# A change to a kernel

A Trainium2 kernel in Tile. Each change is traced through the code before it is run; then its result is given, and at the end why.

## The inputs

From the reference program:

~~~python
D_MODEL = 1024
BATCH = 1
SEQ = 256
DEPTH = 2
GRID_W = 64
CTX_LEN = 256
CHUNK = 128
Q_BLOCK = 128
EPS = 1e-6
ROPE_BASE = 10000.0
ML_HEADS = 4
ML_DQK = D_MODEL // (2 * ML_HEADS)
ML_DV = D_MODEL // (2 * ML_HEADS)
RET_HEADS = 4
RET_DQK = D_MODEL // (2 * RET_HEADS)
RET_DV = D_MODEL // (2 * RET_HEADS)
DA_HEADS = 8
DA_DHEAD = D_MODEL // (2 * DA_HEADS)
DA_DV = 2 * DA_DHEAD
N_GROUPS = 4
EXPERTS_PER_GROUP = 8
N_EXPERTS = N_GROUPS * EXPERTS_PER_GROUP
TOP_K = 2
D_EXPERT = D_MODEL // 2
MOE_BLOCK = 256
N_EVEN = (DEPTH + 1) // 2
N_ODD = DEPTH // 2
EVEN_SPLITS = (ML_HEADS * ML_DQK, ML_HEADS * ML_DQK, ML_HEADS * ML_DV, ML_HEADS * ML_DV,
               2 * ML_HEADS, 2 * ML_HEADS,
               RET_HEADS * RET_DQK, RET_HEADS * RET_DQK, RET_HEADS * RET_DV, RET_HEADS * RET_DV)
EVEN_IN = sum(EVEN_SPLITS)
EVEN_SPLIT_IDX = tuple(int(s) for s in np.cumsum(EVEN_SPLITS)[:-1])
EVEN_MIX_W = ML_HEADS * ML_DV + RET_HEADS * RET_DV
F32 = jnp.float32
~~~

The reference program's inputs, by name, type and shape:

~~~text
x: float32 [1, 256, 1024]
c: float32 [1, 1024]
ctx: float32 [1, 256, 1024]
c_ctx: float32 [1024]
w_mod: float32 [2, 1024, 6144]
b_mod: float32 [2, 6144]
norm1_g: float32 [2, 1024]
norm2_g: float32 [2, 1024]
w_in_even: float32 [1, 1024, 4112]
ml_gate_b: float32 [1, 2, 2, 4]
ml_norm_g: float32 [1, 4, 128]
ret_log_decay: float32 [1, 2, 4]
ret_norm_g: float32 [1, 4, 128]
w_out_even: float32 [1, 1024, 1024]
w_in_odd: float32 [1, 1024, 3072]
da_lambda: float32 [1, 4, 64]
da_norm_g: float32 [1, 8, 128]
w_out_odd: float32 [1, 1024, 1024]
router_g_w: float32 [2, 1024, 4]
router_g_b: float32 [2, 4]
router_e_w: float32 [2, 1024, 32]
router_e_b: float32 [2, 32]
w1: float32 [2, 32, 1024, 512]
w3: float32 [2, 32, 1024, 512]
w2: float32 [2, 32, 512, 1024]
final_norm_g: float32 [1024]
~~~

## The kernel

This version passes the check below. Parts that the changes do not touch are left out, as marked.

~~~python
import itertools
import math
from contextlib import ExitStack
import numpy as np
import concourse.bass as bass
import concourse.tile as tile
from concourse import mybir
from concourse._compat import with_exitstack
F32 = mybir.dt.float32
F32R = mybir.dt.float32r
BF16 = mybir.dt.bfloat16
I32 = mybir.dt.int32
# ... lines 13 to 19 left out
CAP = 64
NEXP = 32
LAM_INIT = 0.8 - 0.6 * math.exp(-0.3)
def _tables():
# ... lines 24 to 28 left out
    cols["iota"] = np.broadcast_to(np.arange(1, CAP + 1, dtype=f), (128, CAP))
# ... lines 30 to 55 left out
    off, at = {}, 0
# ... lines 57 to 63 left out
def tile_backbone(ctx, tc, x, c, ctx_in, c_ctx, w_mod, b_mod, norm1_g, norm2_g, w_in_even, ml_gate_b,
# ... lines 65 to 72 left out
        if DBG is not None and name in DBG:
            nc.sync.dma_start(DBG[name], ap)
    def open_pool(name, bufs=1, side="left", space=None):
# ... lines 76 to 79 left out
    slots, once = [0, 0, 0], []
    keep = open_pool("keep")
# ... lines 82 to 261 left out
        for half in range(2):
# ... lines 263 to 287 left out
        for half in range(2):
# ... lines 289 to 350 left out
        nt = t1 - t0
# ... lines 352 to 372 left out
    class Router:
# ... lines 374 to 405 left out
        def part(self, i0, tiles, banks, m2, rows, pool, pp, lgp, vh, vl, acc):
            m, q = len(tiles), 1 if tiles[0] < 2 else 0
            last = i0 + m == self.nt
# ... lines 409 to 419 left out
            if last:
# ... lines 421 to 426 left out
            for half in range(2):
                hs = slice(512 * half, 512 * half + 512)
                for i, j in enumerate(tiles):
# ... lines 430 to 433 left out
                    end = last and half and i == m - 1
# ... lines 435 to 462 left out
                    v = self.v[:, i] if last else pool.tile([128, 8, 128], F32, tag="vk", bufs=1, name="vk")
# ... lines 464 to 469 left out
                    if not last:
                        self.low(i0 + i, v)
            def filler(src):
                if last:
# ... lines 474 to 510 left out
        def finish(self, rk, idle):
            nt, selb, eg, e = self.nt, self.selb, self.eg, self.e
            for i in range(nt):
                for q in range(i):
                    mm(rk[:, i, :], lhsT=ones_b.to_broadcast([128, 128]), rhs=selb[:, q, :], start=(q == 0), stop=False)
                mm(rk[:, i, :], lhsT=stri_b, rhs=selb[:, i, :], start=(i == 0), stop=True)
            for i in range(nt):
                mm(rk[:, nt, :], lhsT=ones_b.to_broadcast([128, 128]), rhs=selb[:, i, :], start=(i == 0), stop=(i == nt - 1))
            gst, post, got = gs[:, 0:nt], pos[:, 0:nt], go[:, 0:nt]
            V.scalar_tensor_tensor(post, rk[:, 0:nt, :], 1.0, selb[:, 0:nt], op0=ALU.add, op1=ALU.mult)
            for i in range(nt):
                busy(idle, pos[:, i, :], 208)
            def st(name):
                return keep.tile([128, nt], F32, tag=f"r_{name}", name=name)
            def gates():
                V.tensor_scalar(ovf, rk[:, nt, :], CAP + 0.5, None, op0=ALU.is_ge)
                g1, g2 = st("g1"), st("g2")
                V.tensor_reduce(g1, eg, axis=AX.X, op=ALU.add)
                V.scalar_tensor_tensor(g1, e, 1.0, g1, op0=ALU.add, op1=ALU.mult)
                V.reciprocal(g1, g1)
                V.tensor_tensor(g2, e, g1, op=ALU.mult)
                V.tensor_tensor(gst, gst, g1.unsqueeze(2).to_broadcast([128, nt, 32]), op=ALU.mult)
                for i in range(nt):
                    V.scalar_tensor_tensor(gst[:, i], self.sec[:, i], g2[:, i:i + 1], gst[:, i], op0=ALU.mult, op1=ALU.add)
                V.scalar_tensor_tensor(got, post, CAP + 0.5, gst, op0=ALU.is_ge, op1=ALU.mult)
            self.gates = gates
    def row(vec, q, hl, pool, pp, name):
        r = pool.tile([128, D], F32, tag=name, name=name)
        for half, ps in bcast_row(vec, q, hl, pp, "ps"):
            S.activation(r[:, 512 * half:512 * half + 512], ps, AF.Copy)
        return r
    def moe(l, tiles, rt, ahead):
        nt = len(tiles)
        nT = 128 * nt
        nq = 2 if nt == 4 else 1
        vh, vl = rt.vh, rt.vl
        pool = open_pool(f"moe{l}")
        pp = open_pool(f"moeps{l}", space=PSUM)
        w1v = w1[l].rearrange("e (p k) f -> e p k f", k=8)
        w3v = w3[l].rearrange("e (p k) f -> e p k f", k=8)
        w2v = w2[l].rearrange("e (p k) d -> e p k d", k=4)
        sel, xgs, NTMP = {}, {}, 3
        mpool = [open_pool(f"moea{l}")]
        def space(tag, pool=pool):
            return pool.tile([128, 2048], F32R, tag=tag, name="w0")
        at = state["slot"] % len(slots)
        slots[:] = slots[at:] + slots[:at]
        state["slot"] = 0
        slots.append(lambda: space("ws"))
        once[:] = slots
        del once[[n for n, at in enumerate(once) if at == 0][-1]]
        once.insert(7, lambda: space("xg1"))
        extra = [lambda: space("m", mpool[0]), lambda: space("yhl")]
        once.insert(9, extra.pop(l))
        once.insert(11, extra.pop())
        def prep(eg):
            es = slice(4 * eg, 4 * eg + 4)
            sel[eg] = pool.tile([128, nt, 4, CAP], F32R, tag="Pm", bufs=1, name="Pm")
            xgs[eg] = pool.tile([128, 8, 4 * CAP], F32, tag=f"xg{eg % 2}", bufs=1, name="xg")
            return V.tensor_tensor(sel[eg], iota.unsqueeze(1).unsqueeze(1).to_broadcast([128, nt, 4, CAP]),
                                   pos[:, 0:nt, es].unsqueeze(3).to_broadcast([128, nt, 4, CAP]), op=ALU.is_equal)
        def bank(shape, name):
            return pp.tile(shape, F32, tag="x", bufs=4, name=name)
        def gather(eg, kk):
            Pm, xg = sel[eg], xgs[eg]
            pg = bank([128, 2, 4 * CAP], "ga")
            for r in range(2):
                k = 2 * kk + r
                for i in range(nt):
                    rhs = Pm[:, i].rearrange("p e s -> p (e s)")
                    if eg == 0 and i >= nt - 2:
                        mm(pg[:, r, :], lhsT=rt.v[:, i - nt + 2, k, :], rhs=rhs.bitcast(F32), start=(i == 0), stop=(i == nt - 1))
                        continue
                    mm(pg[:, r, :], lhsT=vh[i][:, k, :], rhs=rhs, start=(i == 0), stop=False)
                    mm(pg[:, r, :], lhsT=vl[i][:, k, :], rhs=rhs, start=False, stop=(i == nt - 1))
            S.activation(xg[:, 2 * kk:2 * kk + 2, :], pg, AF.Copy)
        def gated(p):
            Pg = pool.tile([128, nt, 2, CAP], F32, tag="Pg", name="Pg")
            for i in range(nt):
                for q in range(2):
# ... lines 591 to 601 stand in the diff
            return Gm, gsl
        def scatter(Gm, yhl, half, final=False):
            yh, yl = yhl[:, 0, half], yhl[:, 1, half]
            hs = slice(512 * half, 512 * half + 512)
            for i, j in enumerate(tiles):
                sc = bank([128, 512], "sc")
                mm(sc, lhsT=Gm[:, i, :], rhs=yh, start=True, stop=False)
                mm(sc, lhsT=Gm[:, i, :], rhs=yl, start=False, stop=True)
                if nq == 1:
                    V.tensor_tensor(h[j][:, hs], sc, h[j][:, hs], op=ALU.add)
                    yield
                    continue
                tmp = mpool[0].tile([128, 512], F32, tag="tmp", bufs=NTMP, name="tmp")
                V.tensor_tensor(tmp, sc, m5s[0][:, 1 if j < 2 else 0, hs], op=ALU.mult)
                (V if final and half else G).tensor_tensor(h[j][:, hs], h[j][:, hs], tmp, op=ALU.add)
                if final:
                    square(half, j)
                yield
        def square(half, j):
            junk = pool.tile([128, 512], F32, tag="g", bufs=1, name="junk")
            S.activation(junk, h[j][:, 512 * half:512 * half + 512], AF.Square, accum_out=ssq[:, half, j:j + 1])
        m5s = []
        def start():
            mpool.pop().release()
            mpool.append(open_pool(f"moeb{l}"))
            hl = split_rows(mpool[0], msb2, ("tmp", "tmp"), NTMP)
            m5 = mpool[0].tile([128, nq, D], F32, name="m5")
            m5s.append(m5)
            for q in range(nq):
                for half in range(2):
                    ps = bank([128, 512], "bcps")
                    mm(ps, lhsT=sel2[:, 2 + half, q:q + 1].to_broadcast([128, 128]), rhs=hl, start=True, stop=True)
                    S.activation(m5[:, q, 512 * half:512 * half + 512], ps, AF.Copy)
        srcs = []
        late = 2 if nq == 1 else 0
        for e in range(0, NEXP + late, 2):
            if e < NEXP:
                for q in range(2):
                    for half in range(2):
                        srcs += [(w[e + q, :, 4 * half:4 * half + 4, :], (4, 512)) for w in (w1v, w3v)]
            if late <= e < NEXP:
                for kk in range(2):
                    srcs += [(w2v[e + q - late, :, 2 * kk:2 * kk + 2, :], (2, 1024)) for q in range(2)]
        for half in range(late):
            for kk in range(2):
                srcs.append((w2v[NEXP - 2:NEXP, :, 2 * kk:2 * kk + 2, 512 * half:512 * half + 512].rearrange("e p k d -> p e k d"),
                             (2, 2, 512)))
        loaded = []
        def fetch(n):
            for _ in range(min(n, len(srcs))):
                loaded.append(wslot(*srcs.pop(0)))
        def take():
            if not loaded:
                fetch(1)
            return loaded.pop(0)
        def count_overflow():
            novf = pool.tile([128, 1], F32, tag="novf", bufs=1, name="novf")
            V.tensor_reduce(novf, ovf, axis=AX.X, op=ALU.add)
            novi = pool.tile([128, 1], I32, tag="novi", bufs=1, name="novi")
            V.tensor_copy(novi, novf)
            return nc.values_load(novi[0:1, 0:1], min_val=0, max_val=nT * 2 // (CAP + 1))
        def overflow(n_ov):
            ob = pool.tile([128, nt, 128], F32, tag="Pm", bufs=1, name="ob")[:, :, 0:32]
            km = pool.tile([128, 1], F32, tag="okm", bufs=1, name="okm")
            oh = pool.tile([128, 32], F32, tag="Pg", name="ooh")
            eid = pool.tile([128, 1], I32, tag="oid", bufs=1, name="oid")
            gcol = pool.tile([128, nt], F32, tag="ogc", bufs=1, name="ogc")
            def oslot(src):
                v = mpool[0].tile([128, 512], F32, tag="tmp", bufs=NTMP, name="ow")
                nc.sync.dma_start(v, src)
                return v
            with tc.For_i(0, n_ov, 1):
                V.tensor_tensor(oh, ovf, cost, op=ALU.mult)
                V.tensor_reduce(km, oh, axis=AX.X, op=ALU.max)
                V.tensor_scalar(oh, oh, km, None, op0=ALU.is_equal)
                V.tensor_tensor(ovf, ovf, oh, op=ALU.subtract)
                V.tensor_scalar(km, km, -1.0, float(NEXP), op0=ALU.mult, op1=ALU.add)
                V.tensor_copy(eid, km)
                V.tensor_tensor(ob, go[:, 0:nt, :], oh.unsqueeze(1).to_broadcast([128, nt, 32]), op=ALU.mult)
                V.tensor_reduce(gcol, ob, axis=AX.X, op=ALU.add)
                ev = nc.values_load(eid[0:1, 0:1], engines=(mybir.EngineType.SP,), min_val=0, max_val=NEXP - 1)
                for i, j in enumerate(tiles):
# ... lines 684 to 690 left out
                            T.transpose(pt[:, kk, :], vs[:, 4 * half + kk, :], ident)
                        S.activation(xt[:, 4 * half:4 * half + 4, :], pt, AF.Copy)
                    pa = pp.tile([128, 512], F32, tag="f1", bufs=2, name="opa")
                    pb = pp.tile([128, 512], F32, tag="f1", bufs=2, name="opb")
                    for k in range(8):
                        for wv, ps in ((w1v, pa), (w3v, pb)):
                            w = oslot(wv[bass.ds(ev, 1), :, k, :].squeeze(0))
                            mm(ps, lhsT=xt[:, k, :], rhs=w, start=(k == 0), stop=(k == 7))
                    gg = mpool[0].tile([128, 512], F32, tag="tmp", bufs=NTMP, name="og")
                    S.activation(gg, pa, AF.Silu)
                    V.tensor_tensor(gg, gg, pb, op=ALU.mult)
                    gps = bank([128, 4, 128], "ogt")
                    gv = gg.rearrange("s (p k) -> s k p", k=4)
                    for k in range(4):
                        T.transpose(gps[:, k, :], gv[:, k, :], ident)
                    gT = pool.tile([128, 8, 256], F32, tag="xg1", name="ogT").rearrange("p a b -> p (a b)")[:, 0:512].rearrange("p (a b) -> p a b", a=4)
                    S.activation(gT, gps, AF.Copy)
                    y = [pp.tile([128, 512], F32, tag="y", bufs=2, name="oy") for _ in range(2)]
                    for k in range(4):
                        for half in range(2):
                            w = oslot(w2v[bass.ds(ev, 1), :, k, 512 * half:512 * half + 512].squeeze(0))
                            mm(y[half], lhsT=gT[:, k, :], rhs=w, start=(k == 0), stop=(k == 3))
                    for half in range(2):
                        hs = slice(512 * half, 512 * half + 512)
                        tmp = mpool[0].tile([128, 512], F32, tag="tmp", bufs=NTMP, name="otmp")
                        V.scalar_tensor_tensor(tmp, y[half], gcol[:, i:i + 1], m5s[0][:, cq, hs], op0=ALU.mult, op1=ALU.mult)
                        V.tensor_tensor(h[j][:, hs], h[j][:, hs], tmp, op=ALU.add)
        def pe_order():
            order = tc.manual_schedule(engines={mybir.EngineType.PE})
            order.__enter__()
            return order
        def up(p, q, gg):
            xg = xgs[p // 2]
            o1, o3 = (64, 0) if q == 0 else (0, 64)
            f1 = pp.tile([128, 512], F32, tag="f1", bufs=2, name="f1")
            xsl = slice((2 * (p % 2) + q) * CAP, (2 * (p % 2) + q + 1) * CAP)
            for half in range(2):
                if p == 0 and q == 0 and half:
                    for kk in (2, 3):
                        gather(0, kk)
                    with tc.issue_after(chosen.ins):
                        for i in range(nt - 2, nt):
                            rt.low(i, rt.v[:, i - nt + 2])
                wa, wb = take(), take()
                for kk in range(4):
                    k = 4 * half + kk
                    mm(f1[o1:o1 + 64, :], lhsT=xg[:, k, xsl], rhs=wa[:, kk, :], start=(k == 0), stop=(k == 7),
                       tile_position=(0, o1))
                    mm(f1[o3:o3 + 64, :], lhsT=xg[:, k, xsl], rhs=wb[:, kk, :], start=(k == 0), stop=(k == 7),
                       tile_position=(0, o3))
            S.activation(gg[o3:o3 + 64, :], f1[o1:o1 + 64, :], AF.Silu)
            V.tensor_tensor(gg[o3:o3 + 64, :], gg[o3:o3 + 64, :], f1[o3:o3 + 64, :], op=ALU.mult)
        def turn_hidden(gg, tag):
            gps = bank([128, 4, 128], "gt")
            gv = gg.rearrange("s (p k) -> s k p", k=4)
            for k in range(4):
                T.transpose(gps[:, k, :], gv[:, k, :], ident)
            if tag == "g":
                gT = pool.tile([128, 512], F32, tag="g", name="gT")
            else:
                gT = pool.tile([128, 2048], F32R, tag=tag, name="gT").bitcast(F32)[:, 0:512]
            gT = gT.rearrange("p (a b) -> p a b", a=4)
            S.activation(gT, gps, AF.Copy)
            return gT
        def y_banks():
            return [pp.tile([128, 512], F32, tag="y", bufs=2, name="y") for _ in range(2)]
        def down(gT, y):
            for kk in range(2):
                ws = [take(), take()]
                for half in range(2):
                    for r in range(2):
                        k = 2 * kk + r
                        for q in range(2):
                            mm(y[half][64 * q:64 * q + 64, :], lhsT=gT[:, k, 64 * q:64 * q + 64],
                               rhs=ws[q][:, r, 512 * half:512 * half + 512], start=(k == 0), stop=(k == 3),
                               tile_position=(0, 64 * q))
        def down_part(gT, y, half, kk):
            w = take()
            for r in range(2):
                k = 2 * kk + r
# ... lines 771 to 778 stand in the diff
                S.activation(yh, y[half], AF.Copy, scale=gsl)
                V.scalar_tensor_tensor(yl, y[half], gsl, yh.bitcast(F32), op0=ALU.mult, op1=ALU.subtract)
                return
            t = mpool[0].tile([128, 512], F32, tag="tmp", bufs=NTMP, name="tmp")
            V.scalar_tensor_tensor(t, y[half], gsl, m5s[0][:, 0, 512 * half:512 * half + 512], op0=ALU.mult, op1=ALU.mult)
            S.activation(yh, t, AF.Copy)
            V.tensor_tensor(yl, t, yh.bitcast(F32), op=ALU.subtract)
        order = pe_order()
        fetch(12)
        rt.finish(pp.tile([128, nt + 1, 32], F32, tag="f1", bufs=2, name="rank"), bank([128, 512], "idle"))
        chosen = prep(0)
        with tc.issue_after(chosen.ins):
            rt.gates()
        for kk in range(2):
            gather(0, kk)
        npair = NEXP // 2
        ng = npair // 2
        def run(items):
            for _ in items:
                pass
        def some(n):
            for _ in range(n):
                next(pend, None)
        def rest():
            idle = bank([128, 512], "idle")
            for _ in range(4):
                busy(idle, ident[:, 0:32], 352)
        if nq == 2:
            pend = iter(())
            for p in range(npair):
                eg, pi = p // 2, p % 2
                Pg = gated(p)
                gg = pool.tile([128, 512], F32, tag="g", bufs=1, name="g")
                more = eg < ng - 1
                if pi == 0 and more:
                    prep(eg + 1)
                if p == 1:
                    n_ov = count_overflow()
                for q in range(2):
                    up(p, q, gg)
                if p == 1:
                    start()
                some(nt // 2)
                if more:
                    gather(eg + 1, 2 * pi)
                some(nt - 1)
                gT = turn_hidden(gg, "g")
                some(1)
                if more:
                    gather(eg + 1, 2 * pi + 1)
                run(pend)
                Gm, gsl = spread(Pg)
                y = y_banks()
                down(gT, y)
                if p == npair - 1:
                    rest()
                    ahead()
                yhl = split_y()
                for half in range(2):
                    scaled(y, yhl, gsl, half)
                pend = itertools.chain(*[scatter(Gm, yhl, half, p == npair - 1) for half in range(2)])
        else:
            gg = Pg = None
            for p in range(npair):
                eg, pi = p // 2, p % 2
                more = eg < ng - 1
                before, gates = gg, Pg
                gg = pool.tile([128, 512], F32, tag="g", bufs=1, name="g")
                if pi == 0 and more:
                    prep(eg + 1)
                if p == 1:
                    n_ov = count_overflow()
                up(p, 0, gg)
                if p:
                    gT = turn_hidden(before, "yhl")
                up(p, 1, gg)
# ... lines 855 to 864 stand in the diff
                if more:
                    gather(eg + 1, 2 * pi)
# ... lines 867 to 875 stand in the diff
            for half in range(2):
                for kk in range(2):
                    down_part(gT, y, half, kk)
# ... lines 879 to 884 stand in the diff
        order = pe_order()
        if nq == 1:
            for j in tiles:
                square(0, j)
            run(scatter(Gm, yhl, 1))
            for j in tiles:
                square(1, j)
        else:
            run(pend)
            idle = bank([128, 512], "idle")
            for j in tiles[0:2]:
                busy(idle, h[j][:, 992:1024], 320)
        order.__exit__(None, None, None)
        pp.release()
        mpool.pop().release()
        pool.release()
    def out_proj(W, z, acc, acctag, out, ready=None, filler=None, kept=None, keeps=None):
        banks = [acc.tile([128, 512], F32, tag=acctag, name="oacc") for _ in z]
        for k in range(8):
            while ready is not None and not ready(k):
                yield (next(filler) if filler else 0.0) or 0.5
            hi, lo = kept[k] if kept else W.take()
            if keeps is not None:
                keeps.append((hi, lo))
            for d, (t0, ah, al) in zip(banks, z):
                sl = slice(t0, t0 + 128)
                mm(d, lhsT=ah[:, k, sl], rhs=hi, start=(k == 0), stop=False)
                mm(d, lhsT=ah[:, k, sl], rhs=lo, start=False, stop=False)
                mm(d, lhsT=al[:, k, sl], rhs=hi, start=False, stop=(k == 7))
            if k < 7:
                yield 0.7 * len(banks)
        for at, d in zip(out, banks):
            at.append(d)
        yield 0.7 * len(banks)
    dk_scale = 128.0 ** -0.5
    NS, NC0, NE0, NC1 = 10, 5, 2, 4
    wsp = open_pool("wsplit")
    rowp = open_pool("rows0")
    accp = open_pool("acc0", bufs=4, space=PSUM)
    pp = open_pool("ps0", bufs=3, space=PSUM)
    mpp = open_pool("mp0", bufs=1, space=PSUM)
    pool = open_pool("p0", side="right")
    modp = open_pool("modp", side="right")
    def s2k(name):
        return pool.tile([128, 512], F32, tag="s2k", bufs=NS, name=name)
    sh0 = modp.tile([128, 2, 8], F32, name="sh0")
    a10 = modp.tile([128, 2, 8], F32, name="a10")
    def t8(tag, name):
        return pool.tile([128, 4, 512], F32, tag="q8" + tag, name=name)
    sel4 = modp.tile([128, 4], F32, name="sel4")
    idv = ident.rearrange("p (v s q) -> p v s q", v=2, s=2)
    V.tensor_tensor(sel4.rearrange("p (v q) -> p v q", v=2), idv[:, :, 0, 0:2], idv[:, :, 1, 0:2], op=ALU.add)
    junk = [t8("a", "nt_a").rearrange("p (j a) b -> p j (a b)", j=2)[:, j, :] for j in range(2)]
    src = norm_tokens(modp, junk, modp.tile([128, 4, 128], F32, name="dg"), pp, "ps")
    we = w_in_even[0]
    W = Weights(wsp, by_columns(we, (0, 512, 1024, 1536, 2064, 2576, 3088, 3600)))
    def space0(kk):
        return pool.tile([128, 4, 512], F32, tag=("q8e", "q8f", "AT", "q8b", "q8c", "q8d")[kk % 6], name="wm")
    wq = [mod_load(0, space0)]
    prow = modp.tile([128, 2, 512], F32, tag="gm", bufs=2, name="prow")[0:48, 0, 0:128]
    nc.sync.dma_start(prow[0:16, :], norm1_g.rearrange("l (k p) -> (l k) p", p=128))
    nc.sync.dma_start(prow[16:20, :], ml_norm_g[0])
    nc.sync.dma_start(prow[20:24, :], ret_norm_g[0])
    nc.sync.dma_start(prow[24:32, :], da_norm_g[0])
    nc.sync.dma_start(prow[32:48, :], b_mod[0, 0:2 * D].rearrange("(k p) -> k p", p=128))
    W.load(1)
    wq += [mod_load(1, space0), mod_load(2, space0)]
    W.load(1)
    uh, ul = split_tokens()
    def norm_columns():
        pt = pp.tile([128, 48], F32, tag="ps", name="pct")
        T.transpose(pt, prow, ident[0:48, 0:48])
        V.tensor_copy(pcol, pt)
        V.tensor_scalar(pcol[:, 40:48], pcol[:, 40:48], 1.0, None, op0=ALU.add)
    def quarter(qd):
        two = [next(src) for _ in range(2)]
        if qd == 0:
            norm_columns()
        mod_quarter(qd, wq[qd], mpp, "mp", pp, sel4, sh0, a10)
        if qd == 0:
# ... lines 965 to 1011 left out
    def gates():
# ... lines 1013 to 1058 left out
        done.add("gates")
# ... lines 1060 to 1079 left out
    def ml_head(hh):
        yield 0.0, 0.0, "gates"
# ... lines 1082 to 1085 left out
        for d in range(2):
# ... lines 1087 to 1099 left out
            run = None
            for n, j in enumerate(order[d]):
                if run is None:
                    V.tensor_scalar(dm[:, j:j + 1], dm[:, j:j + 1], 0.0, None, op0=ALU.max)
                    V.tensor_scalar(bm[:, j:j + 1], bm[:, j:j + 1], 0.0, None, op0=ALU.max)
                else:
                    V.tensor_tensor(dm[:, j:j + 1], dm[:, j:j + 1], run, op=ALU.max)
                    if n < 3:
                        V.tensor_tensor(bm[:, j:j + 1], bm[:, j:j + 1], run, op=ALU.max)
                run = bm[:, j:j + 1]
# ... lines 1110 to 1324 left out
    def gate_task():
        yield 0.0, 0.0, "mk"
        yield from gates()
# ... lines 1328 to 1464 left out
        for half in range(2):
            yield from chunk("k", full, True, True, half)
            yield from chunk("q", (256, 512), True, True, half)
        for half in range(2):
# ... lines 1469 to 1566 left out
    for half in range(2):
        hs = slice(512 * half, 512 * half + 512)
        G.tensor_tensor(o[:, 1, hs], h[3][:, hs], fg[:, hs], op=ALU.mult)
    for half in range(2):
# ... lines 1571 to 1599 left out
~~~

## The check

Each version is built for the chip and then run in the instruction-level simulator with its race detector on. The run must end, and the outputs must be finite and agree with the reference within bounds. A version can fail by a data race, a semaphore race, a deadlock, NaN or inf, wrong values, a read of memory that it has not written, or a refusal by the build. The simulator fills memory that was never written with NaN and refuses most reads of bytes that still belong to an earlier tile. Tile gives a tile its slot at its first write; tiles of one tag take their slots in the order in which the code first writes them, while other ready work may be reordered; a deadlock over slots is found when the kernel is built.

## Change 1, to the kernel above

~~~diff
--- before.py
+++ after.py
@@ -591,11 +591,14 @@
                     e = 2 * p + q
                     V.tensor_scalar(Pg[:, i, q, :], iota, pos[:, i, e:e + 1], gs[:, i, e:e + 1], op0=ALU.is_equal, op1=ALU.mult)
             return Pg
-        def spread(Pg):
+        def spread(Pg, apart=False):
             gtp = bank([128, nt, 128], "gg")
             for i in range(nt):
                 T.transpose(gtp[:, i, :], Pg[:, i].rearrange("p e s -> p (e s)"), ident)
-            Gm = pool.tile([128, nt, 128], F32R, tag="Gm", name="Gm")
+            if apart:
+                Gm = pool.tile([128, nt, 4, CAP], F32R, tag="Pm", bufs=1, name="Gl")[:, :, 0:2].rearrange("p t e s -> p t (e s)")
+            else:
+                Gm = pool.tile([128, nt, 128], F32R, tag="Gm", name="Gm")
             S.activation(Gm, gtp, AF.Sign)
             gsl = pool.tile([128, 1], F32, tag="gsl", name="gsl")
             V.tensor_reduce(gsl, gtp.rearrange("p a b -> p (a b)"), axis=AX.X, op=ALU.add)
@@ -771,8 +774,8 @@
                 for q in range(2):
                     mm(y[half][64 * q:64 * q + 64, :], lhsT=gT[:, k, 64 * q:64 * q + 64], rhs=w[:, q, r, :],
                        start=(k == 0), stop=(k == 3), tile_position=(0, 64 * q))
-        def split_y():
-            return pool.tile([128, 2, 2, 512], F32R, tag="yhl", bufs=1, name="yhl")
+        def split_y(tag="yhl"):
+            return pool.tile([128, 2, 2, 512], F32R, tag=tag, bufs=1, name="yhl")
         def scaled(y, yhl, gsl, half):
             yh, yl = yhl[:, 0, half], yhl[:, 1, half]
             if nq == 2:
@@ -855,10 +858,10 @@
                 if p == 1:
                     start()
                 if p:
-                    Gm, gsl = spread(gates)
+                    Gm, gsl = spread(gates, p == npair - 1)
                     y = y_banks()
                     down(gT, y)
-                    yhl = split_y()
+                    yhl = split_y("xg1" if p == npair - 1 else "yhl")
                     for half in range(2):
                         scaled(y, yhl, gsl, half)
                 Pg = gated(p)
@@ -867,9 +870,10 @@
                     gather(eg + 1, 2 * pi + 1)
                 if p == npair - 1:
                     gT = turn_hidden(gg, "xg0")
-                if p:
+                if 0 < p < npair - 1:
                     for half in range(2):
                         run(scatter(Gm, yhl, half))
+            before = Gm, yhl
             Gm, gsl = spread(Pg)
             y = y_banks()
             yhl = split_y()
@@ -879,6 +883,9 @@
                     if half and not kk:
                         run(scatter(Gm, yhl, 0))
                 scaled(y, yhl, gsl, half)
+                if not half:
+                    for n in range(2):
+                        run(scatter(*before, n))
             rest()
         order.__exit__(None, None, None)
         overflow(n_ov)
~~~

### Trace

1. The diff by hunk.
 - `spread(Pg, apart=False)`: with `apart`, the sign matrix becomes a view of a tile of tag "Pm" (`pool`, bufs=1) instead of tag "Gm".
 - `split_y(tag="yhl")`: the tag becomes a parameter, with shape [128, 2, 2, 512] F32R unchanged.
 - The one-row branch (nq == 1) at p == npair - 1: `spread(gates, True)` and `split_y("xg1")`.
 - The loop's scatter runs only for `0 < p < npair - 1`. After the loop, `before = Gm, yhl` keeps the last trip's operands.
 - In the tail, after `scaled` of half 0, both halves of `scatter(*before, n)` run. These use "sc" banks (tag "x", 4 bufs) and h.

2. Which calls change? With nt = 4, nq = 2, and that branch calls `spread(Pg)` and `split_y()` with defaults, so it is the same as earlier. With nt = 2, nq = 1, npair = 16 and ng = 8. For p = 1 to 14 the flags are False and "yhl", and scatter still runs inside the loop. Only p = 15 and the tail differ. At p = 0 nothing scatters, as earlier.

3. Shapes. "Pm" is [128, 2, 4, 64] F32R, 2048 bytes per partition, the same as `prep`'s tile. `[:, :, 0:2]` gives [128, 2, 2, 64]. Its e step is 64 and its s run is 64, so "(e s)" merges to 128 contiguous elements, and the t step is 256. The view is [128, 2, 128], the shape of `gtp`. The transpose in `spread` puts the sources "p e s" as (e s), so column order in `Gm[:, i, :]` is token, as for the "Gm" tile. ScalarE reads PSUM and writes SBUF in F32R, which it did for "Gm". "xg1" holds [128, 8, 256] F32 = 8192 bytes, and the new tile is 2·2·512·4 = 8192 bytes. No tag grows.

4. Is the "Pm" slot free at p = 15? `prep(eg + 1)` runs when `pi == 0 and more`. The last is at p = 12 (eg = 6), giving `sel[7]`. Its readers are `gather(7, 0)` and `gather(7, 1)` at p = 12, and kk 2 and 3 at p = 13. At p = 14 and 15, eg = 7, so `more` is False and nothing gathers or prepares. The Sign write at p = 15 therefore waits on matmuls two trips earlier in PE order. No later prep exists. The next owner is `ob` in `overflow`, treated in step 8.

5. Is "xg1" free? `xgs[eg]` has tag `xg{eg % 2}`, and eg = 7 puts `xgs[7]` in "xg1". Its readers are `up(14, q)` and `up(15, q)`. In the p = 15 trip the order is `up(p, 0, gg)`, `turn_hidden(before, "yhl")`, `up(p, 1, gg)`, `spread`, `down`, `split_y`, `scaled`. The first write of the new tile is `S.activation(yh, t, AF.Copy)`, after the final reader `up(15, 1)` in PE order. Using "xg0" here would have met `turn_hidden(gg, "xg0")`, but the code uses the other parity. The weight use of "xg1" is one entry in `once`, placed at index 7, an early load before `prep(1)`/`gather(1)` fill it. Line `wslot` is left out, but the first-use list is not altered.

6. Do the tail's new tiles collide with the held ones? `before` holds "Pm" and "xg1".
 - Tail `spread(Pg)` takes tag "Gm", whose previous occupant is pair 14's sign matrix. Its readers are the scatter of trip 14, which still runs.
 - Tail `split_y()` takes "yhl", whose previous occupant is the gT made by `turn_hidden(before, "yhl")` at p = 15. Its readers are `down(gT, y)` in that trip.
 - The tail's hidden gT is in "xg0", whose `xgs[6]` was last read by `up(13, 1)`.
 
 The four live tiles thus lie in four different tags.

7. Single-buffered scalars. Is `gsl` overwritten early? The tail's `spread` writes a new `gsl`; the old one is read only by `scaled` of p = 15, whose two calls precede it in the trip, and `before` does not carry it. `Pg`: `gated(15)` comes after `spread(gates, ...)` has transposed pair 14's gates, and the tail transposes pair 15's. The y banks (2 bufs): the tail's pair needs both `scaled` reads of p = 15, which need only tmp and "xg1". None of them waits on the deferred scatter.

8. Can the deferral form a cycle over slots? PE order in the tail, from the printed lines: transposes, `down_part` half 0 (kk 0, 1), `scatter(*before, 0)` and `(1)`, `down_part(half 1, kk 0)`, `scatter(Gm, yhl, 0)`, `down_part(half 1, kk 1)`. "Pm" and "xg1" are freed by the deferred matmuls, and their next writers are `ob` and `ogT` inside `overflow`, later still. Each "sc" bank is freed by the VectorE add that reads it, and that add needs only h. With nt = 2 the two deferred calls use 4 banks in turn, so the tag cycles with no holder needing a later PE item. "tmp" (3 bufs) is freed by the ScalarE and VectorE lines of `scaled`. `take()` order over weights is unchanged since scatter takes none. No wait points forward.

9. Who wrote the bytes read? `scatter` reads `yhl[:, 0, half]` and `yhl[:, 1, half]`; for `before`, both halves were written by the loop over `scaled` at p = 15. `Gm[:, i, :]` for i = 0, 1 was written whole by the Sign activation. The unused experts 2 and 3 of the "Pm" tile are never read through this view. For the tail, half 0 of yhl is written before `scatter(Gm, yhl, 0)`, and half 1 is read by `run(scatter(Gm, yhl, 1))` after `overflow`. That call reads tags "Gm" and "yhl", the same as earlier, which the printed overflow lines do not take; lines 684 to 690 are left out.

10. Sums. Pair 14 contributes once, now in the tail (step 1 of the loop guard drops it from trip 15 and `before` restores it for n = 0, 1). Note on naming: the scatter in trip p carries pair p - 1, so trip 15 carries pair 14 and the occupant of "Gm" in step 6 is pair 13's, scattered in trip 14. This corrects the label there; the reader named is right. Pair 15 contributes by the tail calls. The h updates are all VectorE adds on the same rows, with dependencies kept by Tile, and `square(0, j)` follows overflow.

11. PSUM groups: does a scatter placed between y accumulations clear bits? The Trainium skill's PSUM page says `first_mm` clears the bank × quadrants it writes only. The "sc" tiles lie in "x" banks and y in its own, and the deferred calls come after half 0 has stopped anyway.

12. Weighing: no printed line gives a race, cycle, unwritten read or lost term. The riskiest access is the write of the last split into "xg1", and `up(p, 1, gg)` standing before `split_y` closes it; "Pm" closes by the last gather at p = 13. The remaining doubt is in left-out lines. The forecast is that the version passes.

Verdict before the run: it passes the check (chance of passing: 90 in 100).

### Result

The version passed the check.

## Why change 1 passed

A near version deadlocked:

~~~text
DeadlockException: Deadlock detected!
Tile x2_11860 (needed by I-11861, InstDMACopy from kernel.py::1568) is waiting for a slot of tag 'x2' (without tag= or offset=, a tile's tag is its name) of pool 'keep' (bufs=1); all of that tag's slots are held by x2_8986.
Tile ob_11591 (needed by I-11596, BassTileLoopBlock from kernel.py::676) is waiting for a slot of tag 'Pm' of pool 'moe1' (bufs=1); all of that tag's slots are held by Gl_11518.
If the tiles on a line above must be live at the same time, raise bufs= for their tag or give some of them another tag.
  line 1603, in kernel: with tile.TileContext(nc) as tc:
~~~

From that version to this one:

~~~diff
--- before.py
+++ after.py
@@ -592,9 +592,9 @@
                     V.tensor_scalar(Pg[:, i, q, :], iota, pos[:, i, e:e + 1], gs[:, i, e:e + 1], op0=ALU.is_equal, op1=ALU.mult)
             return Pg
-        def spread(Pg, last=False):
+        def spread(Pg, apart=False):
             gtp = bank([128, nt, 128], "gg")
             for i in range(nt):
                 T.transpose(gtp[:, i, :], Pg[:, i].rearrange("p e s -> p (e s)"), ident)
-            if last:
+            if apart:
                 Gm = pool.tile([128, nt, 4, CAP], F32R, tag="Pm", bufs=1, name="Gl")[:, :, 0:2].rearrange("p t e s -> p t (e s)")
             else:
@@ -859,8 +859,8 @@
                     start()
                 if p:
-                    Gm, gsl = spread(gates)
+                    Gm, gsl = spread(gates, p == npair - 1)
                     y = y_banks()
                     down(gT, y)
-                    yhl = split_y()
+                    yhl = split_y("xg1" if p == npair - 1 else "yhl")
                     for half in range(2):
                         scaled(y, yhl, gsl, half)
@@ -875,7 +875,7 @@
                         run(scatter(Gm, yhl, half))
             before = Gm, yhl
-            Gm, gsl = spread(Pg, True)
+            Gm, gsl = spread(Pg)
             y = y_banks()
-            yhl = split_y("xg1")
+            yhl = split_y()
             for half in range(2):
                 for kk in range(2):
~~~

Two of the four tiles alive in the tail borrow tags that `overflow` also uses. `ob` has tag "Pm" and `ogT` has tag "xg1", and both are needed inside the `tc.For_i` block. So whatever holds those slots must have its last reader before `overflow(n_ov)`.

This version lends them to pair 14. `spread(gates, p == npair - 1)` and `split_y("xg1" if p == npair - 1 else "yhl")` make the tiles, and `run(scatter(*before, n))` reads both halves for the last time in the tail, ahead of `overflow`. Pair 15's operands are still read after it by `run(scatter(Gm, yhl, 1))`. They come from `spread(Pg)` and `split_y()`, tags "Gm" and "yhl", which the printed overflow lines do not take.

The near version lent them to pair 15 with `spread(Pg, True)` and `split_y("xg1")`. Its message shows `ob_11591` waiting for "Pm", held by `Gl_11518`: the loop needs a slot whose last reader follows the loop. The message names the slot pair; the later reader comes from the code. The `x2_11860` wait is likely a consequence. "xg1" would have met `ogT` the same way (not run). The rule comes from the code and the message: a bufs=1 slot cannot pass to a tile used in the loop while its holder has a reader that must come after the loop.

On a chip. No chip run of this version is shown, and a pass in the simulator leaves that open.

The trace in hindsight. Steps 8 and 9 decided it: `ob` and `ogT` come after the deferred matmuls, and the call after `overflow` reads only "Gm" and "yhl".

Step 6 is false in "previous occupant is pair 14's sign matrix": trip 14 calls `spread(gates)` on pair 13's gates, as step 10 corrects.

Step 12 named the "xg1" write after `up(p, 1, gg)` as riskiest and closed "Pm" by the last gather. The near run failed at the other end of that "Pm" slot, its release before the overflow loop, which step 8 had covered.

The pass settles the doubts over left-out lines in steps 5 and 9 for the build and simulator only.

To carry over. When a tile is moved to a borrowed single-buffer tag, check its last reader against every later owner of that tag, above all an owner used inside a loop block that stands before that reader.
